# A change to a kernel

A Trainium2 kernel in raw Bass. Each change is traced through the code before it is run; then its result is given, and at the end why.

## The inputs

From the reference program:

~~~python
D_MODEL = 1024
BATCH = 1
SEQ = 256
DEPTH = 2
N_EVEN = (DEPTH + 1) // 2
N_ODD = DEPTH // 2
D_FF = 2816
NORM_EPS = 1e-6
ATTN_HEADS = 8
HEAD_DIM = 64
ATTN_WIDTH = ATTN_HEADS * HEAD_DIM
ROT_DIM = HEAD_DIM // 4
ROPE_THETA = 500000.0
MOBA_BLOCK = 256
MOBA_TOPK = 3
MOBA_Q_CHUNK = 32
LRU_WIDTH = 512
LRU_HEADS = 8
LRU_HEAD_DIM = LRU_WIDTH // LRU_HEADS
LRU_CONV = 4
LRU_C = 8.0
AB_IN = 3 * ATTN_WIDTH + 2 * LRU_WIDTH
AB_OUT = ATTN_WIDTH + LRU_WIDTH
SC_WIDTH = D_MODEL
SC_CONV = 3
D_MIX = D_MODEL
S5_WIDTH = D_MIX // 2
S5_GROUP_CH = 16
S5_GROUPS = S5_WIDTH // S5_GROUP_CH
S5_STATE = 64
S5_CHUNK = 128
GLA_WIDTH = D_MIX - S5_WIDTH
GLA_HEADS = 4
GLA_DK = GLA_WIDTH // 2
GLA_HEAD_K = GLA_DK // GLA_HEADS
GLA_HEAD_V = GLA_WIDTH // GLA_HEADS
GLA_GATE_RANK = 16
GLA_GATE_TAU = 16.0
GLA_CHUNK = 64
IN_SPLITS = (S5_WIDTH, S5_WIDTH + GLA_DK, S5_WIDTH + 2 * GLA_DK, S5_WIDTH + 2 * GLA_DK + GLA_WIDTH, S5_WIDTH + 2 * GLA_DK + 2 * GLA_WIDTH)
N_EXPERTS = 8
def setup_inputs(seed=0):
    out = dict(first_inputs(seed))
    for name, value in second_inputs(seed + 1).items():
        if name != "x":
            out[name + "_2"] = value
    return out
def setup_inputs(seed=0):
    import zlib
    import numpy as np
    out = dict(_drawn_inputs(seed))
    spreads = {}
    factors = {'lru_gate_a_b': 7.186,
     'lru_gate_x_b': 7.593,
     'mod_b_2': 3.749,
     's5_lam_re_2': 64.0,
     's5_lam_im_2': 29.344,
     's5_log_dt_2': 32.472,
     's5_b_re_2': 33.512,
     's5_b_im_2': 43.824,
     's5_c_re_2': 46.816,
     's5_c_im_2': 40.544,
     's5_b_glu_2': 51.32,
     'gla_b_alpha_2': 8.0,
     'gla_head_gain_2': 5.431,
     'moe_b_router_2': 4.804,
     'ln_ffn_b_2': 3.464}
    for name, (base, spread) in spreads.items():
        noise = np.random.default_rng([zlib.crc32(name.encode()), seed]).standard_normal(out[name].shape)
        drawn = base * np.exp(spread * noise) if base else spread * noise
        out[name] = jnp.asarray(drawn.astype(out[name].dtype))
    for name, factor in factors.items():
        out[name] = (out[name] * factor).astype(out[name].dtype)
    return out
~~~

## The kernel

This version passes the check below. Parts that the changes do not touch are left out, as marked.

~~~python
from contextlib import ExitStack
import numpy as np
import concourse.bass as bass
from concourse import mybir
F32 = mybir.dt.float32
F32R = mybir.dt.float32r
I32 = mybir.dt.int32
ALU = mybir.AluOpType
ACT = mybir.ActivationFunctionType
AX = mybir.AxisListType
P = 128
S = 256
NT = S // P
D = 1024
KD = D // P
FF1, FF2 = 2816, 3584
NF1, NF2 = FF1 // P, FF2 // P
HD = 64
NH = 8
NE = 8
BLK = 1024
EPS = 1e-6
LN_EPS = 1e-5
ALPHA = 4.0 ** 0.25
LRU_C = 8.0
TWO_PI = (6.28125, 0.0019350051879882812, 3.0199159819567e-07)
LEVELS = (64, 32, 16, 8, 4, 2, 1)
SUBS = [("ffn", NF1), ("ab", 10), ("ffn", NF1), ("ffn", NF1), ("c", 11), ("ffn", NF1),
        ("mix2", 10), ("ffn", NF2), ("mix2", 10), ("moe", NE * NF2)]
START = [0]
for _, n in SUBS:
    START.append(START[-1] + n)
NU = START[-1] + 1
FSTART = [0]
for kind, n in SUBS:
    FSTART.append(FSTART[-1] + (n if kind in ("ffn", "moe") else 0))
COLS = {}
_at = 0
for name, n in [("c", KD), ("norm_pre", 6 * KD), ("conv_w", 16), ("conv_b", 4), ("ga_b", 4),
                ("gx_b", 4), ("lam", 4), ("c_conv", 3 * KD), ("mod_b", 96), ("s5_d", 8),
                ("glu_b", 8), ("alpha_b", 4), ("re", 32), ("im", 32), ("ldt", 32)]:
    COLS[name] = (_at, n)
    _at += n
NCOL = _at
CONST = {}
# ... lines 46 to 50 left out
NCONST = _at
class Chain:
    def __init__(self, eng, sem):
        self.eng, self.sem, self.n, self.reg = eng, sem, 0, 0
    def link(self, ins):
        self.n += 1
        ins.then_inc(self.sem, 1)
        self.eng.wait_ge(self.sem, self.reg + self.n)
def ge(eng, sm, n, dyn=0):
    if not isinstance(dyn, int):
        eng.wait_ge(sm, dyn + n)
    elif n + dyn > 0:
        eng.wait_ge(sm, n + dyn)
def program(nc, A, out):
    with ExitStack() as ctx:
        def sb(name, shape, dt=F32):
            return ctx.enter_context(nc.sbuf_tensor(name, shape, dt))
        def sem(name):
            return ctx.enter_context(nc.semaphore(name))
# ... lines 70 to 75 left out
        X = sb("residual", [P, NT, D])
        XH, XL = sb("xT_hi", [P, KD, S], F32R), sb("xT_lo", [P, KD, S], F32R)
        MH, ML = sb("mixT_hi", [P, KD, S], F32R), sb("mixT_lo", [P, KD, S], F32R)
        ROW = sb("rows", [P, 3 * D])
        cst = sb("const", [P, NCONST])
        col = sb("cols", [P, NCOL])
        HH = [sb(f"h_hi{i}", [P, S], F32R) for i in range(2)]
        HL = [sb(f"h_lo{i}", [P, S], F32R) for i in range(2)]
        modT = sb("modT", [P, 96])
        small = sb("small", [P, 256])
        s5p = sb("s5p", [P, 27, 32])
        s5i = sb("s5i", [P, 32], I32)
        wau = sb("w_alpha", [16, S])
        RW = sb("router_w", [P, KD, NE])
        scr = sb("scratch", [P, 16384])
        PA = ctx.enter_context(nc.psum_tensor("acc", [P, 4, 512], F32))
        PB = ctx.enter_context(nc.psum_tensor("work", [P, 4, 512], F32))
        def C(name, i=0, n=1):
            return col[:, COLS[name][0] + i:COLS[name][0] + i + n]
        def K(name):
            return cst[:, CONST[name][0]:CONST[name][0] + CONST[name][1]]
        ident = K("ident")
        ones, eps_rms, eps_ln = (small[:, i:i + 1] for i in range(3))
        ss, rs, mu, nmu = (small[:, 8 + 2 * i:10 + 2 * i] for i in range(4))
        lru_k, lru_t = small[:, 16:20], [small[:, 20 + 4 * i:24 + 4 * i] for i in range(5)]
        c_act = small[:, 40:48]
        smax, nmax, ssum, srec = (small[:, 48 + 4 * i:52 + 4 * i] for i in range(4))
        gss, grs = small[:, 64:72], small[:, 72:80]
        rt = [small[:, 80 + 16 * i:96 + 16 * i].rearrange("p (t e) -> p t e", t=NT) for i in range(8)]
        rt1 = [small[:, 208 + 2 * i:210 + 2 * i] for i in range(6)]
        def view(at, n):
            return scr[:, at:at + n]
        XN = view(0, 2048).rearrange("p (t d) -> p t d", t=NT)
        XTF = view(2048, 2048).rearrange("p (k s) -> p k s", k=KD)
        TMP = view(2048, 2048).rearrange("p (t d) -> p t d", t=NT)
        SG = [view(4096 + 256 * i, 256) for i in range(2)]
        HF = [view(4608 + 256 * i, 256) for i in range(2)]
        ACC = view(5120, 2048).rearrange("p (t d) -> p t d", t=NT)
        JUNK = view(7168, 1024)
        E = view(8192, 8192).rearrange("p (c t s) -> p c t s", c=2, t=16)
        ET = view(5120, 2048)
        MACC = view(8192, 4096)
        MW = [view(12288 + 1024 * i, 1024) for i in range(3)]
        QK = view(0, 2048).rearrange("p (k s) -> p k s", k=8)
        LX = view(2048, 1040).rearrange("p (k s) -> p k s", k=4)
        LG, VA = view(3088, 1024), view(4112, 1024).rearrange("p (t d) -> p t d", t=NT)
        PR = [view(5136 + 384 * i, 384) for i in range(2)]
        PT = [view(5904 + 384 * i, 384) for i in range(2)]
        XC, RR, II, AA, TH, UU = (view(6672 + 1024 * i, 1024) for i in range(6))
        ROT = view(12816, 2048).rearrange("p (k s) -> p k s", k=8)
        LGW = ROW[:, 1024:2048].rearrange("p (g t m) -> p g t m", g=2, t=4)
        CXT = [view(256 * i, 256) for i in range(2)]
        CM = [view(512 + 258 * i, 258) for i in range(2)]
        CY = [view(1100 + 256 * i, 256) for i in range(2)]
        UT = view(0, 1024).rearrange("p (k s) -> p k s", k=4)
        QG, KG = view(1024, 512), view(1536, 512)
        AL = view(2048, 256)
        VG = view(2304, 1024).rearrange("p (t d) -> p t d", t=NT)
        GO = view(3328, 1024).rearrange("p (t d) -> p t d", t=NT)
        BT, DF, QS, KS = (view(4352 + 512 * i, 512) for i in range(4))
        MT = view(6400, 1024)
        LT = view(7424, 512)
        GJ = view(7936, 128)
        SC = ROW[:, 0:1536].rearrange("p (w h i) -> p w h i", w=3, h=4)
        OG = ROW[:, 1536:2560].rearrange("p (t d) -> p t d", t=NT)
        HG = ROW[:, 2560:3072]
        SBM = [view(1024 + 512 * i, 512).rearrange("p (c t m) -> p c t m", c=2, t=2) for i in range(2)]
        W = view(2048, 1024).rearrange("p (c t s) -> p c t s", c=2, t=2)
        PP = [view(3072 + 512 * i, 512) for i in range(4)]
        YT = view(5120, 1024).rearrange("p (k s) -> p k s", k=4)
        CRAW = view(6144, 1024).rearrange("p (c t h) -> p c t h", c=2, t=16)
        CS = ROW[:, 0:1536].rearrange("p (c t h) -> p c t h", c=3, t=16)
        GL = view(2048, 1024).rearrange("p (k s) -> p k s", k=4)
        cols_in, consts_in, x_in, router_in = (sem(n) for n in ("cols_in", "consts_in", "x_in", "router_in"))
        gain_in, lruw_in, ln_in, headgain_in, alphaw_in = (
            sem(n) for n in ("gain_in", "lruw_in", "ln_in", "headgain_in", "alphaw_in"))
        s5b_in, s5c_in = [sem(f"s5b_in{i}") for i in range(2)], sem("s5c_in")
        gu_landed = [sem(f"gu_landed{i}") for i in range(2)]
        d_landed = [sem(f"d_landed{i}") for i in range(2)]
        gu_hi, d_hi, gu_lo, d_lo = sem("gu_hi"), sem("d_hi"), sem("gu_lo"), sem("d_lo")
        gu_used, d_used = sem("gu_used"), sem("d_used")
        dve_step, pool_step = sem("dve_step"), sem("pool_step")
        small_ready, c_act_done = sem("small_ready"), sem("c_act_done")
        par_exp, par_angle, par_trig, par_ready = (sem("par_" + n) for n in ("exp", "angle", "trig", "ready"))
        mod_in = [sem(f"mod_in{i}") for i in range(3)]
        mod_term, mod_sums, mod_cols, mod_ready = (sem("mod_" + n) for n in ("term", "sums", "cols", "ready"))
        silu_done, h_ready = sem("silu_done"), sem("h_ready")
        sq_done, root_done, x_done, mean_done = (sem(n) for n in ("sq_done", "root_done", "x_done", "mean_done"))
        xn_done, xt_ps, xt_f, xt_h, xt_l = (sem(n) for n in ("xn_done", "xt_ps", "xt_f", "xt_h", "xt_l"))
        t_evac = sem("t_evac")
        mix_h, mix_l = sem("mix_h"), sem("mix_l")
        gt_ps = sem("gt_ps")
        a = {n: sem("ab_" + n) for n in (
            "v_sb", "rot", "roped", "scores", "masked", "nmax", "exp", "probs", "pT", "pT_sb", "av",
            "conv", "gates", "sig", "la", "ea", "neg", "root", "rec", "gelu")}
        c_x, c_y = sem("c_x_copied"), sem("c_y")
        g = {n: sem("gla_" + n) for n in (
            "vg_sb", "z", "zabs", "zexp", "diff", "exp", "qks", "scores", "masked", "o", "sq",
            "root", "gout", "og", "oT")}
        s = {n: sem("s5_" + n) for n in (
            "table", "c_ready", "bu", "bu_used", "prod", "y", "ysum", "gelu", "yh", "yl", "sig", "gated")}
        logits, route_d, route_e, moe_acc, out_done = (
            sem(n) for n in ("logits", "route_d", "route_e", "moe_acc", "out_done"))
        T_OF = {"ab": 16, "mix2": 9}
        TSTART = [0]
        for kind, _ in SUBS:
            TSTART.append(TSTART[-1] + T_OF.get(kind, 0))
        MIXES = {"ab": 5, "c": 8, "mix2": 3}
        MSTART = [0]
        for kind, _ in SUBS:
            MSTART.append(MSTART[-1] + MIXES.get(kind, 0))
        MOD_AT = [0, 2, 3]
        MOD_START = [START[b] for b in MOD_AT]
        SECOND = 6
        def tile2(x):
            return x.rearrange("p a b -> p (a b)")
        def c_bank(n, i):
            return (PA if n % 2 else PB)[:, i, 0:S]
        block = ctx.enter_context(nc.Block())
        @block.sync
        def _(sp):
            sp.dma_start(col[:, :], A["cols"]).then_inc(cols_in, 16)
            sp.dma_start(cst[:, :], A["consts"]).then_inc(consts_in, 16)
            def load(n, dyn=0):
                k = n % 2
                ge(sp, gu_lo, n - 1, dyn)
                sp.dma_start(raw_gu[k][:, :], A["w_gu"][dyn + n]).then_inc(gu_landed[k], 16)
                ge(sp, d_lo, n - 1, dyn)
                sp.dma_start(raw_d[k][:, :], A["w_d"][dyn + n]).then_inc(d_landed[k], 16)
            sp.dma_start(X[:, :, :], A["x"].rearrange("(t p) d -> p t d", p=P)).then_inc(x_in, 16)
# ... lines 206 to 216 left out
        def _(act):
            def hi_gu(n, dyn=0):
                k = n % 2
                act.wait_ge(gu_landed[k], dyn * 8 + 16 * (n // 2 + 1))
                ge(act, gu_used, n - 1, dyn)
                act.activation(wh_gu[k][:, :, :, :].rearrange("p a k n -> p (a k n)"), raw_gu[k][:, :],
                               ACT.Copy).then_inc(gu_hi, 1)
            def hi_d(n, dyn=0):
                k = n % 2
                act.wait_ge(d_landed[k], dyn * 8 + 16 * (n // 2 + 1))
                ge(act, d_used, n - 1, dyn)
                act.activation(wh_d[k][:, :], raw_d[k][:, :], ACT.Copy).then_inc(d_hi, 1)
            def hi(n, dyn=0):
                hi_gu(n, dyn)
                hi_d(n, dyn)
            sums = [0]
            def squares(t, src, bias=None):
                ge(act, sq_done, sums[0])
                act.activation(JUNK, src, ACT.Square, accum_out=ss[:, t:t + 1],
                               **({} if bias is None else {"bias": bias})).then_inc(sq_done, 1)
                sums[0] += 1
            def root(eps):
                act.wait_ge(sq_done, sums[0])
                act.activation(rs, ss, ACT.Sqrt, bias=eps, scale=1.0 / D).then_inc(root_done, 1)
            def pre(b):
# ... lines 242 to 253 left out
            def post(b):
                if b < SECOND:
                    act.wait_ge(d_used, START[b + 1])
                    for t in range(NT):
                        squares(t, tile2(PA[:, 2 * t:2 * t + 2, :]))
                    root(eps_rms)
                else:
                    act.wait_ge(mean_done, b - SECOND + 1)
                    for t in range(NT):
                        squares(t, TMP[:, t, :], nmu[:, t:t + 1])
                    root(eps_ln)
            def ffn(n0, dyn, nf):
                def steps(at):
                    for n in (n0, n0 + 1):
                        hi_gu(n + 1, at)
                        ge(act, gu_used, n + 1, at)
                        act.activation(SG[n % 2], PB[:, n % 2, 0:S], ACT.Silu).then_inc(silu_done, 1)
                        hi_d(n + 1, at)
                if n0 == 0:
                    steps(0)
                with act.Fori(1 if n0 == 0 else 0, nf // 2) as j:
                    steps(dyn + j * 2)
            def mix_hi(dst, src):
                act.activation(dst, src, ACT.Copy).then_inc(mix_h, 1)
            def ab(b):
                U = START[b]
                for u in range(7):
                    hi(U + u + 1)
                for h in range(NH):
                    act.wait_ge(a["nmax"], h + 1)
                    for q, (at, n) in enumerate(((0, P), (P, S))):
                        m = 2 * (h % 2) + q
                        act.activation(PR[h % 2][:, at:at + n], PR[h % 2][:, at:at + n], ACT.Exp,
                                       bias=nmax[:, m:m + 1], accum_out=ssum[:, m:m + 1]).then_inc(a["exp"], 1)
                    act.wait_ge(a["pT"], h + 1)
# ... lines 289 to 307 left out
            def cmix(b):
                U = START[b]
                for n in range(8):
                    hi(U + n + 1)
                    act.wait_ge(d_used, U + n + 1)
                    act.activation(CXT[n % 2], c_bank(n, 2), ACT.Copy).then_inc(c_x, 1)
                    act.wait_ge(c_y, n + 1)
                    mix_hi(MH[:, n, :], CY[n % 2])
                for u in range(8, 11):
                    hi(U + u + 1)
            def mix2(b):
# ... lines 319 to 329 left out
                for t in range(NT):
                    for h in range(4):
                        ge(act, g["sq"], 8 * n + 4 * t + h)
                        act.activation(GJ, PB[:, t, h * P:(h + 1) * P], ACT.Square,
                                       accum_out=gss[:, 4 * t + h:4 * t + h + 1]).then_inc(g["sq"], 1)
# ... lines 335 to 352 left out
            def moe(b):
                act.wait_ge(route_d, 1)
                act.activation(rt1[3], rt1[2], ACT.Exp).then_inc(route_e, 1)
                with act.Fori(0, NE) as e:
                    ffn(START[b], e * NF2, NF2)
# ... lines 358 to 383 left out
        def _(dve):
            chain = Chain(dve, dve_step)
            link = chain.link
            TT, TS, STT = dve.tensor_tensor, dve.tensor_scalar, dve.scalar_tensor_tensor
            def lo_gu(n, dyn=0):
                k = n % 2
                ge(dve, gu_hi, n + 1, dyn)
                wh, wl = (w[k][:, :, :, :].rearrange("p a k n -> p (a k n)") for w in (wh_gu, wl_gu))
                TT(wl, raw_gu[k][:, :], wh.bitcast(F32), ALU.subtract).then_inc(gu_lo, 1)
            def lo_d(n, dyn=0):
                k = n % 2
                ge(dve, d_hi, n + 1, dyn)
                TT(wl_d[k][:, :], raw_d[k][:, :], wh_d[k][:, :].bitcast(F32), ALU.subtract).then_inc(d_lo, 1)
            def lo(n, dyn=0):
                lo_gu(n, dyn)
                lo_d(n, dyn)
            def parameters():
# ... lines 401 to 404 left out
                def q(i):
                    return s5p[:, i, :]
# ... lines 407 to 409 left out
                link(TT(q(2), im, q(0), ALU.mult))
                link(TS(s5i[:, :], q(2), 1.0 / (2 * np.pi), None, ALU.mult))
                link(dve.tensor_copy(q(3), s5i[:, :]))
                link(STT(q(4), q(3), -TWO_PI[0], q(2), ALU.mult, ALU.add))
                link(STT(q(4), q(3), -TWO_PI[1], q(4), ALU.mult, ALU.add))
                link(STT(q(4), q(3), -TWO_PI[2], q(4), ALU.mult, ALU.add))
                link(TS(q(5), q(4), 3.1415925, -3.1415925, ALU.min, ALU.max))
                link(STT(q(7), q(5), -1.0, q(5), ALU.mult, ALU.max))
                link(TS(lru_t[1], lru_t[0], 1.0, None, ALU.add))
                TS(q(6), q(7), -1.0, float(np.pi / 2), ALU.mult, ALU.add).then_inc(par_angle, 1)
                dve.wait_ge(par_trig, 6)
                link(STT(q(13), q(8), 1.0, q(9), ALU.add, ALU.mult))
                link(TS(q(14), q(13), 1.0, None, ALU.add))
                TT(q(15), q(13), q(11), ALU.mult)
                link(TT(q(16), q(12), q(12), ALU.mult))
# ... lines 425 to 430 left out
                TT(q(21), q(17), re, ALU.mult)
                TT(q(22), q(18), im, ALU.mult)
                TT(q(23), q(18), re, ALU.mult)
                link(TT(q(24), q(17), im, ALU.mult))
                link(TT(q(21), q(21), q(22), ALU.add))
                link(TT(q(23), q(23), q(24), ALU.subtract))
                link(TT(q(25), q(21), q(20), ALU.mult))
                link(TT(q(26), q(23), q(20), ALU.mult))
                e_, w_, ln_, one_, d_ = lru_t
                link(TS(d_, w_, -1.0, None, ALU.add))
                link(TS(one_, d_, 0.0, None, ALU.is_equal))
                link(TT(d_, d_, one_, ALU.add))
                link(dve.reciprocal(d_, d_))
                link(TT(ln_, ln_, one_, ALU.add))
                link(TT(d_, d_, ln_, ALU.mult))
                link(TT(d_, d_, e_, ALU.mult))
                TS(lru_k, d_, -LRU_C, None, ALU.mult).then_inc(par_ready, 1)
            def modulation(i):
                v = slice(32 * i, 32 * i + 32)
                dve.wait_ge(mod_cols, i + 1)
                TT(modT[:, v], PB[:, 2, 0:32], C("mod_b", 32 * i, 32), ALU.add).then_inc(mod_ready, 1)
                if i == 2:
                    dve.wait_ge(mod_ready, 3)
                    for at in (8, 32, 56, 80):
                        last = TS(modT[:, at:at + 8], modT[:, at:at + 8], 1.0, None, ALU.add)
                    last.then_inc(mod_ready, 1)
                    dve.wait_ge(mod_ready, 4)
            roots = [0]
            def rstd():
                roots[0] += 1
                dve.wait_ge(root_done, roots[0])
                link(dve.reciprocal(rs, rs))
            def pre(b):
                if b < SECOND:
                    rstd()
                    for t in range(NT):
                        last = TS(XN[:, t, :], X[:, t, :], rs[:, t:t + 1], None, ALU.mult)
                    last.then_inc(xn_done, 1)
                m = 48 * ((b - SECOND) // 2) + 24 * (b % 2)
                for j in range(4):
                    dve.wait_ge(xt_ps, 4 * b + j + 1)
                    for k in (2 * j, 2 * j + 1):
                        src = PB[:, j, (k % 2) * S:(k % 2 + 1) * S]
                        if b < SECOND:
                            last = TS(XTF[:, k, :], src, C("norm_pre", 8 * b + k), None, ALU.mult)
                        else:
                            last = TS(XTF[:, k, :], src, modT[:, m + 8 + k:m + 9 + k], modT[:, m + k:m + k + 1],
                                      ALU.mult, ALU.add)
                    last.then_inc(xt_f, 1)
                for j in range(4):
                    dve.wait_ge(xt_h, 4 * b + j + 1)
                    TT(XL[:, 2 * j:2 * j + 2, :], XTF[:, 2 * j:2 * j + 2, :],
                       XH[:, 2 * j:2 * j + 2, :].bitcast(F32), ALU.subtract).then_inc(xt_l, 1)
                dve.wait_ge(xt_l, 4 * (b + 1))
            def post(b):
                if b < SECOND:
# ... lines 487 to 499 left out
                dve.wait_ge(gt_ps, n + 1)
                link(TS(ROW[:, 0:D], tile2(PB[:, 2:4, :]), 1.0, None, ALU.add))
                if moe_sum:
                    dve.wait_ge(moe_acc, NE + 1)
# ... lines 504 to 512 left out
                link(last)
                TS(nmu, mu, -1.0 / D, None, ALU.mult).then_inc(mean_done, 1)
                dve.wait_ge(mean_done, n + 1)
                rstd()
                for t in range(NT):
                    last = TS(X[:, t, :], TMP[:, t, :], nmu[:, t:t + 1], rs[:, t:t + 1], ALU.add, ALU.mult)
                link(last)
                dve.wait_ge(ln_in, 32 * (n + 1))
# ... lines 521 to 526 left out
            def ffn(n0, dyn, nf, f0, fdyn):
                steps, reg = chain.n, chain.reg
                with dve.Fori(0, nf // 2) as j:
                    at, chain.n, chain.reg = dyn + j * 2, steps, reg + j * 4
                    for r, n in enumerate((n0, n0 + 1)):
                        k = n % 2
                        lo_gu(n + 1, at)
                        dve.wait_ge(silu_done, fdyn + j * 2 + (f0 + r + 1))
                        link(TT(HF[k], SG[k], PB[:, k, S:2 * S], ALU.mult))
                        link(dve.tensor_copy(HH[k][:, :], HF[k]))
                        TT(HL[k][:, :], HF[k], HH[k][:, :].bitcast(F32), ALU.subtract).then_inc(h_ready, 1)
                        lo_d(n + 1, at)
                chain.n, chain.reg = steps + 2 * nf, reg
            mixed = [0]
            def mix_lo(dst, src, hi_part):
                mixed[0] += 1
                dve.wait_ge(mix_h, mixed[0])
                TT(dst, src, hi_part.bitcast(F32), ALU.subtract).then_inc(mix_l, 1)
            def product(n, part):
                dve.wait_ge(d_used if part == 2 else gu_used, n + 1)
            def evac(b, i, copy, n, part):
                product(n, part)
                copy(PB[:, (TSTART[b] + i) % 4, 0:S]).then_inc(t_evac, 1)
            def to(dst):
                return lambda ps: dve.tensor_copy(dst, ps)
            def ab(b):
                U = START[b]
# ... lines 554 to 571 left out
                for t in range(4):
                    xc = XC[:, t * S:(t + 1) * S]
                    link(TS(xc, LX[:, t, 1:257], C("conv_w", t), C("conv_b", t), ALU.mult, ALU.add))
                    link(STT(xc, LX[:, t, 2:258], C("conv_w", 4 + t), xc, ALU.mult, ALU.add))
                    link(STT(xc, LX[:, t, 3:259], C("conv_w", 8 + t), xc, ALU.mult, ALU.add))
                    STT(xc, LX[:, t, 4:260], C("conv_w", 12 + t), xc, ALU.mult, ALU.add).then_inc(a["conv"], 1)
                for h in range(NH):
# ... lines 579 to 585 left out
                    link(dve.reduce_max(smax[:, m + 1:m + 2], PR[k][:, P:3 * P], AX.X))
                    TS(nmax[:, m:m + 2], smax[:, m:m + 2], -1.0, None, ALU.mult).then_inc(a["nmax"], 1)
                    dve.wait_ge(a["exp"], 2 * h + 2)
                    link(dve.reciprocal(srec[:, m:m + 2], ssum[:, m:m + 2]))
                    TS(PR[k][:, 0:P], PR[k][:, 0:P], srec[:, m:m + 1], None, ALU.mult)
                    TS(PR[k][:, P:3 * P], PR[k][:, P:3 * P], srec[:, m + 1:m + 2], None, ALU.mult).then_inc(a["probs"], 1)
                    if k:
                        mix_lo(ML[:, h // 2, :], PB[:, 2 + (h // 2) % 2, 0:S], MH[:, h // 2, :])
                dve.wait_ge(a["sig"], 4)
                dve.wait_ge(a["conv"], 4)
                for t in range(4):
                    last = TS(RR[:, t * S:(t + 1) * S], RR[:, t * S:(t + 1) * S], lru_k[:, t:t + 1], None, ALU.mult)
                last.then_inc(a["la"], 1)
                dve.wait_ge(a["sig"], 8)
# ... lines 600 to 605 left out
                for t in range(4):
                    v = slice(t * S, (t + 1) * S)
                    last = dve.tensor_tensor_scan(TH[:, v], AA[:, v], II[:, v], 0.0, ALU.mult, ALU.add)
                link(last)
# ... lines 610 to 614 left out
            def cmix(b):
                U = START[b]
                dve.memset(CM[0][:, 0:2], 0.0)
                link(dve.memset(CM[1][:, 0:2], 0.0))
                for n in range(8):
# ... lines 620 to 623 left out
                    link(TT(CM[k][:, 2:258], gate_c, CXT[k], ALU.mult))
                    link(TS(CY[k], CM[k][:, 0:256], C("c_conv", n), None, ALU.mult))
                    link(STT(CY[k], CM[k][:, 1:257], C("c_conv", 8 + n), CY[k], ALU.mult, ALU.add))
                    link(STT(CY[k], CM[k][:, 2:258], C("c_conv", 16 + n), CY[k], ALU.mult, ALU.add))
# ... lines 628 to 631 left out
            def gla(b):
                U, n = START[b], (b - SECOND) // 2
                scaled = [lambda ps, k=k: TS(QG[:, k * S:(k + 1) * S], ps, HD ** -0.5, None, ALU.mult)
                          for k in range(2)]
                copies = scaled + [to(KG[:, 0:S]), to(KG[:, S:2 * S]), to(AL)] + [to(UT[:, t, :]) for t in range(4)]
# ... lines 637 to 660 left out
                def masked(level, item, pair):
                    m = ident.unsqueeze(1) if level is None else masks[:, level:level + 1, :]
                    m = m.broadcast_to([P, 4, P])
                    dst = SC[:, 0:2] if item == 0 else MT.rearrange("p (w h i) -> p w h i", w=2, h=4)
                    for t in range(2):
                        last = TT(dst[:, t], PB[:, 2 * pair + t, :].rearrange("p (h i) -> p h i", h=4), m, ALU.mult)
                    return last
# ... lines 668 to 688 left out
                for t in range(NT):
                    for h in range(4):
                        last = TS(OG[:, t, h * P:(h + 1) * P], PB[:, t, h * P:(h + 1) * P],
                                  grs[:, 4 * t + h:4 * t + h + 1], None, ALU.mult)
                link(last)
# ... lines 694 to 699 left out
                for t in range(NT):
                    tok = slice(t * P, (t + 1) * P)
                    mix_lo(ML[:, 4:8, tok], PB[:, 2 + t, :].rearrange("p (k s) -> p k s", k=4), MH[:, 4:8, tok])
            def s5(b):
# ... lines 704 to 713 left out
                link(TT(CS[:, 2], t3[2], t3[3], ALU.add))
                link(TS(CS[:, 2], CS[:, 2], -1.0, None, ALU.mult))
                def skip(t):
                    dve.wait_ge(s["y"], 8 * n + 2 * t + 2)
                    STT(YT[:, t, :], UT[:, t, :], C("s5_d", 4 * n + t), PB[:, t, 0:S],
                        ALU.mult, ALU.add).then_inc(s["ysum"], 1)
                PP3 = [x.rearrange("p (t s) -> p t s", t=2) for x in PP]
                for r in range(8):
                    R = 8 * n + r
# ... lines 723 to 734 left out
                    for c in range(2):
                        for t in range(2):
                            at = 16 * n + 2 * r + t
                            last = dve.tensor_tensor_scan(W[:, c, t, :], s5p[:, 14, at:at + 1].broadcast_to([P, S]),
                                                          W[:, c, t, :], 0.0, ALU.mult, ALU.add)
                    link(last)
# ... lines 741 to 755 left out
            def moe(b):
                L, key, oh1, oh2, comb, tmp, bias, w8 = rt
                m1, m2, d, ed, w1, w2 = rt1
                def over(x):
                    return x.unsqueeze(2).broadcast_to([P, NT, NE])
# ... lines 761 to 763 left out
                def largest(m, one_hot):
                    link(dve.reduce_max(m, L, AX.X))
                    link(TT(key, L, over(m), ALU.is_equal))
                    link(TT(key, key, w8, ALU.mult))
                    link(dve.reduce_max(w2, key, AX.X))
                    link(TT(one_hot, key, over(w2), ALU.is_equal))
                largest(m1, oh1)
                link(TS(tmp, oh1, -1.0, 1.0, ALU.mult, ALU.add))
                link(TT(L, L, tmp, ALU.mult))
                link(STT(L, oh1, -3.0e38, L, ALU.mult, ALU.add))
                largest(m2, oh2)
                TT(d, m2, m1, ALU.subtract).then_inc(route_d, 1)
                dve.wait_ge(route_e, 1)
                link(TS(w2, ed, 1.0, None, ALU.add))
                link(dve.reciprocal(w1, w2))
                link(TT(w2, ed, w1, ALU.mult))
# ... lines 780 to 797 left out
            for b, (kind, nf) in enumerate(SUBS):
                pre(b)
                if kind == "ffn":
                    ffn(START[b], 0, nf, FSTART[b], 0)
                    if b in MOD_AT:
                        modulation(MOD_AT.index(b))
                elif kind == "ab":
                    ab(b)
# ... lines 806 to 814 left out
        def _(pool):
            chain = Chain(pool, pool_step)
            link = chain.link
            TT = pool.tensor_tensor
            def table(n):
                pw = s5p[:, 2:4, 16 * n:16 * n + 16]
                t0, t1 = s5p[:, 4, 16 * n:16 * n + 16], s5p[:, 5, 16 * n:16 * n + 16]
                pool.memset(E[:, 0, :, 0:1], 1.0)
                pool.memset(E[:, 1, :, 0:1], 0.0)
                pool.tensor_copy(pw[:, 0], s5p[:, 11, 16 * n:16 * n + 16])
                link(pool.tensor_copy(pw[:, 1], s5p[:, 10, 16 * n:16 * n + 16]))
                w = 1
                while w < S:
                    pr, pi = (pw[:, c].unsqueeze(2).broadcast_to([P, 16, w]) for c in range(2))
                    et = ET[:, 0:16 * w].rearrange("p (t s) -> p t s", t=16)
                    re0, im0 = E[:, 0, :, 0:w], E[:, 1, :, 0:w]
                    re1, im1 = E[:, 0, :, w:2 * w], E[:, 1, :, w:2 * w]
                    TT(re1, re0, pr, ALU.mult)
                    link(TT(et, im0, pi, ALU.mult))
                    link(TT(re1, re1, et, ALU.subtract))
                    TT(im1, re0, pi, ALU.mult)
                    link(TT(et, im0, pr, ALU.mult))
                    link(TT(im1, im1, et, ALU.add))
                    w *= 2
                    if w < S:
                        TT(t0, pw[:, 0], pw[:, 0], ALU.mult)
                        link(TT(t1, pw[:, 1], pw[:, 1], ALU.mult))
                        link(TT(pw[:, 1], pw[:, 0], pw[:, 1], ALU.mult))
                        TT(pw[:, 0], t0, t1, ALU.subtract)
                        link(TT(pw[:, 1], pw[:, 1], pw[:, 1], ALU.add))
                pool.memset(small[:, 6:7], 0.0).then_inc(s["table"], 1)
            def modulation(i):
                if i == 0:
                    pool.wait_ge(c_act_done, 1)
                def load(n, dyn=0):
                    if i or n >= 3:
                        ge(pool, mod_term, 32 * i + n - 2, dyn)
                    pool.dma_start(MW[n % 3], A["w_mod"][dyn + (32 * i + n)]).then_inc(mod_in[n % 3], 16)
                loads = [11, 11, 10]
                for n in range(3):
                    load(n)
                for n in range(32):
                    acc, c = MACC[:, (n // 8) * BLK:(n // 8 + 1) * BLK], c_act[:, n % 8:n % 8 + 1]
                    pool.wait_ge(mod_in[n % 3], 16 * (loads[n % 3] * i + n // 3 + 1))
                    if n % 8 == 0:
                        pool.tensor_scalar(acc, MW[n % 3], c, None, ALU.mult).then_inc(mod_term, 1)
                    else:
                        link(pool.tensor_scalar(MW[n % 3], MW[n % 3], c, None, ALU.mult))
                        TT(acc, acc, MW[n % 3], ALU.add).then_inc(mod_term, 1)
                    pool.wait_ge(mod_term, 32 * i + n + 1)
                    if n + 3 < 32:
                        load(n + 3)
                pool.memset(small[:, 7:8], 0.0).then_inc(mod_sums, 1)
            pool.dma_start(rt[6], A["router_b"]).then_inc(router_in, 16)
            pool.dma_start(rt[7], A["first"]).then_inc(router_in, 16)
            pool.dma_start(RW[:, :, :], A["router_w"]).then_inc(router_in, 16)
            for b, (kind, _) in enumerate(SUBS):
                if b < SECOND:
                    if b:
                        pool.wait_ge(x_done, b)
                    pool.dma_start(ROW[:, 0:D], A["norm_post"][b:b + 1, :].broadcast_to([P, D])).then_inc(gain_in, 16)
                    if b == 0:
                        pool.dma_start(LGW, A["lru_gates"]).then_inc(lruw_in, 16)
                    if b in MOD_AT:
                        modulation(MOD_AT.index(b))
                    if b == 5:
                        pool.wait_ge(par_ready, 1)
                        table(0)
                    continue
                n = (b - SECOND) // 2
                pool.wait_ge(x_done, b)
                if kind == "mix2":
                    pool.dma_start(HG, A["head_gain"][n:n + 1, :].broadcast_to([P, 512])).then_inc(headgain_in, 16)
                    pool.dma_start(wau[:, :], A["w_alpha"][n]).then_inc(alphaw_in, 16)
                    for j in range(8):
                        pool.wait_ge(g["exp"], 8 * n + j + 1)
                        if j:
                            pool.wait_ge(g["scores"], 9 * n + j + 1)
                        TT(QS, DF, QG, ALU.mult).then_inc(g["qks"], 1)
                        TT(KS, DF, KG, ALU.mult).then_inc(g["qks"], 1)
                    pool.wait_ge(g["og"], n + 1)
                    pool.dma_start(CRAW, A["s5_c"][n]).then_inc(s5c_in, 16)
                    for r in range(8):
                        if r >= 2:
                            pool.wait_ge(s["bu"], 8 * n + r - 1)
                        pool.dma_start(SBM[r % 2], A["s5_b"][n, r]).then_inc(s5b_in[r % 2], 16)
                    pool.wait_ge(s["y"], 8 * (n + 1))
                pool.dma_start(ROW[:, D:2 * D], A["ln_g"][b - SECOND:b - SECOND + 1, :].broadcast_to([P, D])).then_inc(ln_in, 16)
                pool.dma_start(ROW[:, 2 * D:3 * D], A["ln_b"][b - SECOND:b - SECOND + 1, :].broadcast_to([P, D])).then_inc(ln_in, 16)
                if b == SECOND + 1:
                    table(1)
        @block.tensor
        def _(pe):
            def mm3(out_, w, m, start, stop):
                pe.matmul(out_, w[0], m[0], start=start, stop=False)
                pe.matmul(out_, w[0], m[1], start=False, stop=False)
                return pe.matmul(out_, w[1], m[0], start=False, stop=stop)
            def gu_block(n, half, out_, mh, ml, ks=KD):
                k_ = n % 2
                for k in range(ks):
                    last = mm3(out_, (wh_gu[k_][:, half, k, :], wl_gu[k_][:, half, k, :]),
                               (mh[:, k, :], ml[:, k, :]), k == 0, k == ks - 1)
                return last
            def d_block(n, out_, mh, ml):
                k_ = n % 2
                wh, wl = (w[k_][:, :].rearrange("p (k n) -> p k n", k=KD) for w in (wh_d, wl_d))
                for k in range(KD):
                    last = mm3(out_, (wh[:, k, :], wl[:, k, :]), (mh[:, k, :], ml[:, k, :]), k == 0, k == KD - 1)
                return last
            def flat(n, part):
                k = n % 2
                if part == 2:
                    return wh_d[k][:, :], wl_d[k][:, :]
                return tuple(w[k][:, part].rearrange("p k n -> p (k n)") for w in (wh_gu, wl_gu))
            def row_block(n, part, lhs, start, stop):
                wh, wl = flat(n, part)
                for t in range(NT):
                    for h in range(2):
                        last = mm3(PA[:, 2 * t + h, :], tuple(x[:, t * P:(t + 1) * P] for x in lhs),
                                   (wh[:, h * 512:(h + 1) * 512], wl[:, h * 512:(h + 1) * 512]), start, stop)
                return last
            def pre(b):
                if b < SECOND:
                    pe.wait_ge(xn_done, b + 1)
                else:
                    pe.wait_ge(x_done, b)
                if b == 0:
                    pe.wait_ge(consts_in, 16)
                src = XN if b < SECOND else X
                for j in range(4):
                    for k in (2 * j, 2 * j + 1):
                        for t in range(NT):
                            at = (k % 2) * S + t * P
                            last = pe.transpose(PB[:, j, at:at + P], src[:, t, k * P:(k + 1) * P], ident)
                    last.then_inc(xt_ps, 1)
                pe.wait_ge(xt_l, 4 * (b + 1))
            def gate_rows(b):
                m = 48 * ((b - SECOND) // 2) + 24 * (b % 2) + 16
                for k in range(KD):
                    last = pe.matmul(PB[:, 2 + k // 4, (k % 4) * P:(k % 4 + 1) * P],
                                     modT[:, m + k:m + k + 1].broadcast_to([P, P]), ident, start=True, stop=True)
                last.then_inc(gt_ps, 1)
            def gate_up(n, dyn=0):
                ge(pe, gu_lo, n + 1, dyn)
                gu_block(n, 0, PB[:, n % 2, 0:S], XH, XL)
                gu_block(n, 1, PB[:, n % 2, S:2 * S], XH, XL).then_inc(gu_used, 1)
            def down(n, dyn, f, fdyn, start, stop):
                ge(pe, d_lo, n + 1, dyn)
                ge(pe, h_ready, f + 1, fdyn)
                row_block(n, 2, (HH[n % 2], HL[n % 2]), start, stop).then_inc(d_used, 1)
            def mod_columns(i):
                pe.wait_ge(mod_sums, i + 1)
                for k in range(32):
                    last = pe.matmul(PB[:, 2, k:k + 1], MACC[:, k * P:(k + 1) * P], ones, start=True, stop=True)
                last.then_inc(mod_cols, 1)
            def ffn(n0, dyn, nf, f0, fdyn):
                gate_up(n0, dyn)
                gate_up(n0 + 1, dyn)
                down(n0, dyn, f0, fdyn, True, False)
                with pe.Fori(0, nf // 2 - 1) as j:
                    for r in (2, 3):
                        gate_up(n0 + r, dyn + j * 2)
                        down(n0 + r - 1, dyn + j * 2, f0 + r - 1, fdyn + j * 2, False, False)
                if n0 in MOD_START:
                    mod_columns(MOD_START.index(n0))
                down(n0 + nf - 1, dyn, f0 + nf - 1, fdyn, False, True)
            def unit(n, parts):
                pe.wait_ge(gu_lo, n + 1)
                last = parts[0](n, 0)
                if parts[1]:
                    last = parts[1](n, 1)
                last.then_inc(gu_used, 1)
                pe.wait_ge(d_lo, n + 1)
                parts[2](n, 2).then_inc(d_used, 1)
            count = [0]
            def T(n, part):
                i = count[0]
                count[0] += 1
                if i >= 4:
                    pe.wait_ge(t_evac, i - 3)
                ps = PB[:, i % 4, 0:S]
                return gu_block(n, part, ps, XH, XL) if part < 2 else d_block(n, ps, XH, XL)
            def wide(bank, kk):
                def block_(n, part):
                    wh, wl = (w.rearrange("p (k n) -> p k n", k=2) for w in flat(n, part))
                    for k in range(2):
                        for t in range(NT):
                            m = slice(t * P, (t + 1) * P)
                            last = mm3(PA[:, bank + t, :], (XH[:, 2 * kk + k, m], XL[:, 2 * kk + k, m]),
                                       (wh[:, k, :], wl[:, k, :]), kk == 0 and k == 0, kk == 3 and k == 1)
                    return last
                return block_
            def rows(k, lhs):
                return lambda n, part: row_block(n, part, lhs(k), k == 0, k == KD - 1)
            def mix(k):
                return MH[:, k, :], ML[:, k, :]
            def project(b, first):
                pe.wait_ge(mix_l, MSTART[b + 1])
                r = [rows(k, mix) for k in range(KD)]
                unit(first, r[0:3])
                unit(first + 1, r[3:6])
                unit(first + 2, [r[6], None, r[7]])
            def ab(b):
                U = START[b]
# ... lines 1019 to 1033 left out
                def scores(h):
                    if h >= 2:
                        pe.wait_ge(a["masked"], h - 1)
                    q, t = slice(64 * (h % 2), 64 * (h % 2) + 64), h // 2
                    pe.matmul(PB[:, h % 2, 0:P], QK[q, t, 0:P], QK[q, 4 + t, 0:P], start=True, stop=True)
                    pe.matmul(PB[:, h % 2, P:3 * P], QK[q, t, P:S], QK[q, 4 + t, :], start=True,
                              stop=True).then_inc(a["scores"], 1)
# ... lines 1041 to 1067 left out
            def cmix(b):
                U = START[b]
                for n in range(8):
                    if n >= 2:
                        pe.wait_ge(c_y, n - 1)
                    def tile(i, n=n):
                        return lambda u, part: (gu_block(u, part, c_bank(n, i), XH, XL) if part < 2
                                                else d_block(u, c_bank(n, i), XH, XL))
                    unit(U + n, [tile(0), tile(1), tile(2)])
                project(b, U + 8)
            def mix2(b):
# ... lines 1079 to 1091 left out
                def pair_scores(q, k, pair):
                    for t in range(2):
                        for h in range(4):
                            hp, tok = slice(64 * (h % 2), 64 * (h % 2) + 64), (h // 2) * S + t * P
                            at = (2 * t + h // 2) * P
                            last = pe.matmul(PB[:, 2 * pair + h % 2, at:at + P], k[hp, tok:tok + P],
                                             q[hp, tok:tok + P], start=True, stop=True)
                    return last
                pe.wait_ge(g["zabs"], n + 1)
                pair_scores(QG, KG, 0).then_inc(g["scores"], 1)
                for j in range(8):
# ... lines 1103 to 1107 left out
                    for h in range(4):
                        hp, tok = slice(64 * (h % 2), 64 * (h % 2) + 64), (h // 2) * S
                        at = (h // 2) * P
                        last = pe.matmul(PB[:, 2 + h % 2, at:at + P], KS[hp, tok:tok + P], QS[hp, tok + P:tok + S],
                                         start=True, stop=True)
                    last.then_inc(g["scores"], 1)
                pe.wait_ge(g["masked"], 9 * (n + 1))
                pe.wait_ge(g["vg_sb"], 2 * (n + 1))
                for h in range(4):
                    v0, v1 = (VG[:, t, h * P:(h + 1) * P] for t in range(2))
                    o = slice(h * P, (h + 1) * P)
                    odd, r = h % 2, h // 2
                    pe.matmul(PB[:, 0, o], SC[:, odd, r, :], v0, start=True, stop=True)
# ... lines 1121 to 1128 left out
                def bu(r):
                    R = 8 * n + r
                    pe.wait_ge(s5b_in[r % 2], 16 * (4 * n + r // 2 + 1))
                    if r >= 2:
                        pe.wait_ge(s["bu_used"], R - 1)
                    for c in range(2):
                        for t in range(2):
                            last = pe.matmul(PA[:, 2 * (r % 2) + c, t * S:(t + 1) * S], SBM[r % 2][:, c, t, :],
                                             UT[:, r // 2, :], start=True, stop=True)
                    last.then_inc(s["bu"], 1)
# ... lines 1139 to 1152 left out
                def glu(j):
                    def block_(n_, part):
                        wh, wl = (w.rearrange("p (k n) -> p k n", k=4) for w in flat(n_, part))
                        for c in range(2):
                            m = slice(c * P, (c + 1) * P)
                            for k in range(4):
                                last = mm3(PB[:, 2 * j + c, 0:S], (wh[:, k, m], wl[:, k, m]),
                                           (XH[:, k, :], XL[:, k, :]), k == 0, k == 3)
                        return last
                    return block_
                unit(U + 6, [glu(0), None, glu(1)])
                project(b, U + 7)
            def moe(b):
                for t in range(NT):
                    for k in range(KD):
                        last = pe.matmul(PB[:, 2, 8 * t:8 * t + 8], XTF[:, k, t * P:(t + 1) * P], RW[:, k, :],
                                         start=k == 0, stop=k == KD - 1)
                last.then_inc(logits, 1)
                with pe.Fori(0, NE) as e:
                    pe.wait_ge(moe_acc, e + 1)
                    ffn(START[b], e * NF2, NF2, FSTART[b], e * NF2)
# ... lines 1174 to 1189 left out
def kernel(**inputs):
    import concourse.bacc as bacc
    from concourse.bass_utils import run_bass_kernel_spmd
    I = {k: np.asarray(v) for k, v in inputs.items()}
    w_gu = np.zeros((NU, P, 2, BLK), np.float32)
    w_d = np.zeros((NU, P, BLK), np.float32)
    def put(n, part, block):
        if part == 2:
            w_d[n] = block
        else:
            w_gu[n, :, part] = block
    def tcol(w, j):
        c = w[:, j * P:(j + 1) * P]
        if c.shape[1] < P:
            c = np.pad(c, ((0, 0), (0, P - c.shape[1])))
        return c.reshape(KD, P, P).transpose(1, 0, 2).reshape(P, BLK)
    def wide(w, i):
        return w[2 * i * P:(2 * i + 2) * P].reshape(2, P, 512).transpose(1, 0, 2).reshape(P, BLK)
    def rows(w, k):
        return w[k * P:(k + 1) * P]
    def put_ffn(n, wg, wu, wd):
        for f in range(wg.shape[1] // P):
            put(n + f, 0, tcol(wg, f))
            put(n + f, 1, tcol(wu, f))
            put(n + f, 2, rows(wd, f))
    def put_list(n, blocks):
        for i, blk in enumerate(blocks):
            if blk is not None:
                put(n + i // 3, i % 3, blk)
    w_mod = I["mod_w_2"].reshape(2, KD, P, 6, BLK).transpose(0, 3, 1, 2, 4).reshape(96, P, BLK)
# ... lines 1220 to 1236 left out
    for e in range(NE):
        put_ffn(START[9] + e * NF2, I["moe_w_gate_2"][0, e], I["moe_w_up_2"][0, e], I["moe_w_down_2"][0, e])
    def cols(x):
        return np.asarray(x, np.float32).reshape(-1, P).T
    parts = {
# ... lines 1242 to 1295 left out
    aps = {n: nc.dram_tensor("in_" + n, x.shape, mybir.dt.from_np(x.dtype), kind="ExternalInput").ap()
           for n, x in arrays.items()}
    out = nc.dram_tensor("out", (S, D), F32, kind="ExternalOutput").ap()
# ... lines 1299 to 1302 left out
~~~

## The check

Each version is built for the chip and then run in the instruction-level simulator with its race detector on. The run must end, and the outputs must be finite and agree with the reference within bounds. A version can fail by a data race, a semaphore race, a deadlock, NaN or inf, wrong values, a read of memory that it has not written, or a refusal by the build. The simulator fills memory that was never written with NaN and refuses most reads of bytes that still belong to an earlier tile. The race detector takes semaphore waits and drains, with what follows from them, as order. Queue order serves between TensorE's matmuls and transposes, except in the row-tile case below; on another engine it does not order a compute instruction's write after an earlier compute instruction's read, whatever the distance. It also counts as data races, when nothing orders them, two engines on one PSUM bank and 32-partition quadrant, reads included; two matmuls from different row tiles of one tiling mode into one bank and quadrant; and two Pool instructions in which different Q7 cores both read or both write the same 16 partitions, the cores being counted from each operand's start partition. A wait on an engine's compute instruction covers its earlier compute instructions. Most reads of SBUF or PSUM bytes last written under another tensor's name are refused, padding included.

## Change 1, to the kernel above

~~~diff
--- before.py
+++ after.py
@@ -114,7 +114,7 @@
         JUNK = view(7168, 1024)
         E = view(8192, 8192).rearrange("p (c t s) -> p c t s", c=2, t=16)
         ET = view(5120, 2048)
-        MACC = view(8192, 4096)
+        MACC = view(0, 3072)
         MW = [view(12288 + 1024 * i, 1024) for i in range(3)]
         QK = view(0, 2048).rearrange("p (k s) -> p k s", k=8)
         LX = view(2048, 1040).rearrange("p (k s) -> p k s", k=4)
@@ -158,7 +158,7 @@
         small_ready, c_act_done = sem("small_ready"), sem("c_act_done")
         par_exp, par_angle, par_trig, par_ready = (sem("par_" + n) for n in ("exp", "angle", "trig", "ready"))
         mod_in = [sem(f"mod_in{i}") for i in range(3)]
-        mod_term, mod_sums, mod_cols, mod_ready = (sem("mod_" + n) for n in ("term", "sums", "cols", "ready"))
+        mod_term, mod_sums, mod_cols, mod_copied = (sem("mod_" + n) for n in ("term", "sums", "cols", "copied"))
         silu_done, h_ready = sem("silu_done"), sem("h_ready")
         sq_done, root_done, x_done, mean_done = (sem(n) for n in ("sq_done", "root_done", "x_done", "mean_done"))
         xn_done, xt_ps, xt_f, xt_h, xt_l = (sem(n) for n in ("xn_done", "xt_ps", "xt_f", "xt_h", "xt_l"))
@@ -184,7 +184,7 @@
         MSTART = [0]
         for kind, _ in SUBS:
             MSTART.append(MSTART[-1] + MIXES.get(kind, 0))
-        MOD_AT = [0, 2, 3]
+        MOD_AT = [0, 2, 3, 7]
         MOD_START = [START[b] for b in MOD_AT]
         SECOND = 6
         def tile2(x):
@@ -446,15 +446,12 @@
                 link(TT(d_, d_, e_, ALU.mult))
                 TS(lru_k, d_, -LRU_C, None, ALU.mult).then_inc(par_ready, 1)
             def modulation(i):
-                v = slice(32 * i, 32 * i + 32)
+                v = slice(24 * i, 24 * i + 24)
                 dve.wait_ge(mod_cols, i + 1)
-                TT(modT[:, v], PB[:, 2, 0:32], C("mod_b", 32 * i, 32), ALU.add).then_inc(mod_ready, 1)
-                if i == 2:
-                    dve.wait_ge(mod_ready, 3)
-                    for at in (8, 32, 56, 80):
-                        last = TS(modT[:, at:at + 8], modT[:, at:at + 8], 1.0, None, ALU.add)
-                    last.then_inc(mod_ready, 1)
-                    dve.wait_ge(mod_ready, 4)
+                TT(modT[:, v], PB[:, 2, 0:24], C("mod_b", 24 * i, 24), ALU.add).then_inc(mod_copied, 1)
+                dve.wait_ge(mod_copied, i + 1)
+                v = slice(24 * i + 8, 24 * i + 16)
+                link(TS(modT[:, v], modT[:, v], 1.0, None, ALU.add))
             roots = [0]
             def rstd():
                 roots[0] += 1
@@ -846,23 +843,23 @@
             def modulation(i):
                 if i == 0:
                     pool.wait_ge(c_act_done, 1)
+                pool.wait_ge(xt_l, 4 * (MOD_AT[i] + 1))
                 def load(n, dyn=0):
                     if i or n >= 3:
-                        ge(pool, mod_term, 32 * i + n - 2, dyn)
-                    pool.dma_start(MW[n % 3], A["w_mod"][dyn + (32 * i + n)]).then_inc(mod_in[n % 3], 16)
-                loads = [11, 11, 10]
+                        ge(pool, mod_term, 24 * i + n - 2, dyn)
+                    pool.dma_start(MW[n % 3], A["w_mod"][dyn + (24 * i + n)]).then_inc(mod_in[n % 3], 16)
                 for n in range(3):
                     load(n)
-                for n in range(32):
+                for n in range(24):
                     acc, c = MACC[:, (n // 8) * BLK:(n // 8 + 1) * BLK], c_act[:, n % 8:n % 8 + 1]
-                    pool.wait_ge(mod_in[n % 3], 16 * (loads[n % 3] * i + n // 3 + 1))
+                    pool.wait_ge(mod_in[n % 3], 16 * (8 * i + n // 3 + 1))
                     if n % 8 == 0:
                         pool.tensor_scalar(acc, MW[n % 3], c, None, ALU.mult).then_inc(mod_term, 1)
                     else:
                         link(pool.tensor_scalar(MW[n % 3], MW[n % 3], c, None, ALU.mult))
                         TT(acc, acc, MW[n % 3], ALU.add).then_inc(mod_term, 1)
-                    pool.wait_ge(mod_term, 32 * i + n + 1)
-                    if n + 3 < 32:
+                    pool.wait_ge(mod_term, 24 * i + n + 1)
+                    if n + 3 < 24:
                         load(n + 3)
                 pool.memset(small[:, 7:8], 0.0).then_inc(mod_sums, 1)
             pool.dma_start(rt[6], A["router_b"]).then_inc(router_in, 16)
@@ -901,6 +898,8 @@
                     pool.wait_ge(s["y"], 8 * (n + 1))
                 pool.dma_start(ROW[:, D:2 * D], A["ln_g"][b - SECOND:b - SECOND + 1, :].broadcast_to([P, D])).then_inc(ln_in, 16)
                 pool.dma_start(ROW[:, 2 * D:3 * D], A["ln_b"][b - SECOND:b - SECOND + 1, :].broadcast_to([P, D])).then_inc(ln_in, 16)
+                if b in MOD_AT:
+                    modulation(MOD_AT.index(b))
                 if b == SECOND + 1:
                     table(1)
         @block.tensor
@@ -950,6 +949,8 @@
                 pe.wait_ge(xt_l, 4 * (b + 1))
             def gate_rows(b):
                 m = 48 * ((b - SECOND) // 2) + 24 * (b % 2) + 16
+                if b in MOD_AT:
+                    pe.wait_ge(mod_copied, MOD_AT.index(b) + 1)
                 for k in range(KD):
                     last = pe.matmul(PB[:, 2 + k // 4, (k % 4) * P:(k % 4 + 1) * P],
                                      modT[:, m + k:m + k + 1].broadcast_to([P, P]), ident, start=True, stop=True)
@@ -964,7 +965,7 @@
                 row_block(n, 2, (HH[n % 2], HL[n % 2]), start, stop).then_inc(d_used, 1)
             def mod_columns(i):
                 pe.wait_ge(mod_sums, i + 1)
-                for k in range(32):
+                for k in range(24):
                     last = pe.matmul(PB[:, 2, k:k + 1], MACC[:, k * P:(k + 1) * P], ones, start=True, stop=True)
                 last.then_inc(mod_cols, 1)
             def ffn(n0, dyn, nf, f0, fdyn):
~~~

### Trace

1. The hunks, in order.
   - `MACC` moves from scratch columns 8192–12287 to 0–3071.
   - Semaphore `mod_ready` becomes `mod_copied`.
   - `MOD_AT` gains sub-layer 7, so `MOD_START` gains `START[7]`.
   - DVE `modulation` handles 24 columns of `modT` and adds 1.0 to eight of them each time.
   - Pool `modulation` waits on `xt_l`, and runs 24 units with 8 loads per `MW` slot.
   - Pool calls `modulation` in the second half, before `table(1)`.
   - PE `gate_rows` waits on `mod_copied` where b is in `MOD_AT`.
   - PE `mod_columns` runs 24 columns into `PB` bank 2.

2. Indices. `w_mod` is reshaped from (layer, 6 parts, 8 k-tiles), so unit 24i+n holds part n//8 and k-tile n%8 of group i. Four groups of 24 give 96 units. The last trip, i=3 and n=23, loads unit 95. `acc` takes blocks 0, 1, 2, that is 3072 columns, equal to the new `MACC`. `mod_columns` reads 24·128 = 3072, all written. `modT` slices are 0–23, 24–47, 48–71, 72–95, and `mod_b` has 96 columns. The removed list (8, 32, 56, 80) equals 24i+8 for i=0..3. Each index agrees.

3. Slot counts. Units n%3 = 0 number eight (0, 3, ..., 21), as do the other two residues. The wait is `16 * (8 * i + n // 3 + 1)`: i=0, n=0 gives 16; i=1, n=12 gives 16·13; i=3, n=23 gives 16·32, the slot's total. For reuse, load(0) of group 1 waits for `mod_term` 22, which is unit 21, the last user of slot 0. load(n+3) waits for 24i+n+1, after unit n has read the slot. Only one load per slot is in flight, so these waits are exact.

4. Does the new `MACC` overwrite `XN` (0–2047) or `XTF` (2048–4095) while they are needed? Pool now runs `pool.wait_ge(xt_l, 4 * (MOD_AT[i] + 1))`: 4, 12, 16, 32. `xt_l` comes from the DVE subtraction that reads `XTF`, behind `xt_h`, hence behind ACT's conversion. `xt_f` follows `xt_ps`, so the `XN` transposes are also past. The ffn sub-layers then work from `XH`, `XL`, `SG` at 4096 and `HF` at 4608, all above 3072. The wait closes the question for the current sub-layer.

5. What of later writers over `MACC`? `mod_columns` reads it on PE and signals `mod_cols`. DVE waits `mod_cols, i + 1` before it goes on to `post(b)` and the next `pre`, where `TMP`, `XN` and `XTF` are written. Sub-layer 3 is followed by cmix, where ACT writes `CXT` at 0–511 after `d_used` of a later PE unit; that wait covers the earlier PE read. The accumulator is free by then.

6. What of earlier users at sub-layer 7, where `XN` is not rewritten? Sub-layer 6 leaves `UT` (0–1023), `SBM` (1024–2047) and `W`/`GL` (2048–3071). Pool waits `x_done` 7 at the top of the pass. That follows the post step of 6, which needs the projection, which PE runs after the `bu` matmuls reading `UT` and `SBM`. Each `SBM` DMA was awaited by PE. `QG`/`KG` reads by Pool were signalled through `qks` before that. Parts of post and mix2 are left out, but the printed chain orders these reads.

7. `MW` (12288–15359) lies inside `E` (8192–16383). At b=7 the loads overwrite table 0, last read in sub-layer 6, before `x_done` 7. `table(1)` comes after `modulation` on Pool and writes `E` afresh. By then every Pool read of `MW` was waited on: `link` after the scaling, and `mod_term` after the sum. `ET` at 5120 is outside both. Table 1 is thus built whole, and still before Pool's pass for 8. At b=5 the table is built after the last early modulation. No stale row remains.

8. Can a deadlock arise at b=7? Pool issues the `ln_g` and `ln_b` DMAs first, then waits `xt_l` 32, which DVE supplies in `pre(7)` without Pool. Pool's third wait source is its own DMAs. PE runs gate/up and down steps, then `mod_columns` waits `mod_sums` 4. DVE ends ffn(7) with data PE has already issued, then waits `mod_cols` 4. PE issues the last `down`, which needs `h_ready` given before DVE's modulation. `gate_rows(7)` waits `mod_copied` 4. Its call site is in lines left out; placed after ffn, the wait is met. At b=0 the new `xt_l` wait likewise depends only on `pre(0)`.

9. PSUM bank 2 at b=7. `pre(7)` transposes are read before PE passes `xt_l` 32, so `mod_columns` writes a free bank. DVE then reads columns 0–23 in the TT that increments `mod_copied`. `gate_rows` would write bank 2 next, from TensorE against a VectorE read; the Trainium skill's PSUM page counts any such overlap in one bank and quadrant as a collision. The added wait orders it. ACT in ffn reads banks 0 and 1, and `down` writes `PA`. The early groups are followed by transposes behind `xn_done`, which DVE gives after its modulation.

10. `modT` reads. `pre(6)`, `pre(7)` and `pre(8)` use groups 0, 1, 2, finished in sub-layers 0, 2 and 3. `pre(9)` uses 80–87 and 72–79, group 3, finished in 7. `gate_rows(7)` reads 40–47 while DVE may write 72–95: disjoint. The add-one TS waits on its own TT through `mod_copied`, then is linked. The four links advance `chain.n`, which later ffn calls take as their base. `c_act` (small 40–47) overlaps no printed view, so it survives to b=7.

11. Legality: Pool touches SBUF only, and all operands start at partition 0. Could an unseen line still name `mod_ready`? The printed uses were all in the replaced block; nothing printed shows another.

12. Weighing: every suspicion closed. The riskiest new access is the fourth `mod_columns` and its DVE copy sharing bank 2 with `gate_rows(7)`, closed by `pe.wait_ge(mod_copied, MOD_AT.index(b) + 1)`; the moved `MACC` is closed by the `xt_l` and `mod_cols` waits. The forecast is a pass, with left-out call sites as the remaining doubt.

Verdict before the run: it passes the check (chance of passing: 87 in 100).

### Result

The version passed the check.

## Why change 1 passed

A near version failed with a data race:

~~~text
PsumBankConflict: PSUM bank conflict (core 0): DVE READ(work) and the earlier PE WRITE(work) both use PSUM bank 6, partitions 0-31, and nothing orders them: the earlier instruction is PE instruction #9117 and engine DVE is only synchronized with PE instructions through #9102.
Prior Instruction I-7716 :  PE Matmult out=[dt.float32@work_set+1280:[[2048, 128], [1, 128]]] in=[dt.float32@const_set:[[2048, 128], [1, 128]], dt.float32@modT_set+42:[[96, 128], [0, 128]]] start_tensor_calc=True stop_tensor_calc=True tile_size=(128, 128) tile_position=(0, 0) 
[cut]
~~~

From that version to this one:

~~~diff
--- before.py
+++ after.py
@@ -159,5 +159,5 @@
         par_exp, par_angle, par_trig, par_ready = (sem("par_" + n) for n in ("exp", "angle", "trig", "ready"))
         mod_in = [sem(f"mod_in{i}") for i in range(3)]
-        mod_term, mod_sums, mod_cols = (sem("mod_" + n) for n in ("term", "sums", "cols"))
+        mod_term, mod_sums, mod_cols, mod_copied = (sem("mod_" + n) for n in ("term", "sums", "cols", "copied"))
         silu_done, h_ready = sem("silu_done"), sem("h_ready")
         sq_done, root_done, x_done, mean_done = (sem(n) for n in ("sq_done", "root_done", "x_done", "mean_done"))
@@ -449,5 +449,6 @@
                 v = slice(24 * i, 24 * i + 24)
                 dve.wait_ge(mod_cols, i + 1)
-                link(TT(modT[:, v], PB[:, 2, 0:24], C("mod_b", 24 * i, 24), ALU.add))
+                TT(modT[:, v], PB[:, 2, 0:24], C("mod_b", 24 * i, 24), ALU.add).then_inc(mod_copied, 1)
+                dve.wait_ge(mod_copied, i + 1)
                 v = slice(24 * i + 8, 24 * i + 16)
                 link(TS(modT[:, v], modT[:, v], 1.0, None, ALU.add))
@@ -949,4 +950,6 @@
             def gate_rows(b):
                 m = 48 * ((b - SECOND) // 2) + 24 * (b % 2) + 16
+                if b in MOD_AT:
+                    pe.wait_ge(mod_copied, MOD_AT.index(b) + 1)
                 for k in range(KD):
                     last = pe.matmul(PB[:, 2 + k // 4, (k % 4) * P:(k % 4 + 1) * P],
~~~

The weakest place is sub-layer 7, where two users of `PB` bank 2 meet on PE's queue. `mod_columns(3)` fills columns 0 to 23, DVE's TT reads `PB[:, 2, 0:24]`, and `gate_rows(7)` rewrites the bank. Between the two PE writers stands only the last `down`, which waits `h_ready`, given before DVE's read.

`pe.wait_ge(mod_copied, MOD_AT.index(b) + 1)` closes it: value 4 arrives only from that TT.

The near version put the TT under `link`, whose semaphore no printed PE line awaits. Its message names a PE matmul reading `modT_set+42` and writing `work_set+1280`: `gate_rows(7)` at k=2, since m = 40 and 2·512 + 256 = 1280. The DVE instruction is cut, but in the printed code the modulation TT is the only DVE read of bank 2 between the `mod_cols` wait and the `gt_ps` wait, and ordering `gate_rows(7)` after that TT removed the fault. The ids fit: from #9102, 12 matmuls of `row_block` and three of `gate_rows` reach #9117.

The rule, in the message and on the Trainium skill's PSUM page, is that two engines on one bank and quadrant need an order. On a chip the page predicts collision and wrong data; not run there.

Groups 0 to 2 need no such wait: PE's next transposes stand behind `xn_done`, which DVE gives later. The earlier kernel had only those groups.

The trace in hindsight. The forecast was right. Step 9 decided it: it named the bank 2 overlap between DVE's TT and `gate_rows(7)` and the added wait that orders it. No conclusion proved false here. One detail of step 2 is wrong: unit 95 is loaded in trip n = 20, by `load(n + 3)`, and trip n = 23 loads nothing and only uses it. The recount agrees: 96 units, 16·13 and 16·32 on the slots, `xt_l` values 4, 12, 16 and 32, gate columns 40–47. Step 6 rested partly on left-out lines of post and mix2, step 8 on the unprinted call site of `gate_rows`, and step 11 on no unseen use of `mod_ready`. The pass settles these for the simulator. The near message also supports step 8's placement, with `gate_rows(7)` after the last `down`.

To carry over. When a PSUM-using stage moves to a later point in a kernel, find the next TensorE writer of that bank there and check that it waits for the other engine's read; the wait that protected the old place may not exist at the new one.
